# A change to a kernel

A Trainium2 kernel in raw Bass for eight cores. Each change is traced through the code before it is run; then its result is given, and at the end why.

## The inputs

From the reference program:

~~~python
D_MODEL = 1024
BATCH = 8
SEQ = 2048
DEPTH = 2
DEC_BATCH = 128
DEC_SEQ = 8
PAST_LEN = 16384
PAGE_SIZE = 128
LRU_WIDTH = 3 * D_MODEL // 2
LRU_BLOCKS = 8
LRU_BLOCK = LRU_WIDTH // LRU_BLOCKS
LRU_CONV = 4
LRU_C = 8.0
GLA_HEADS = 4
GLA_DK = D_MODEL // (2 * GLA_HEADS)
GLA_DV = D_MODEL // GLA_HEADS
GLA_RANK = 16
GLA_TAU = 16.0
GLA_CHUNK = 64
D_FF = ((8 * D_MODEL // 3 + 127) // 128) * 128
FFN_CONV = 3
NORM_EPS = 1e-6
IN_SIZES = (LRU_WIDTH, LRU_WIDTH, GLA_HEADS * GLA_DK, GLA_HEADS * GLA_DK, GLA_HEADS * GLA_DV,
            GLA_HEADS * GLA_DV, GLA_RANK, D_MODEL, D_MODEL)
N_IN = sum(IN_SIZES)
kernel_name = "hybrid_rglru_gla_convffn_adaln_step"
def setup_inputs(seed: int = 0) -> dict:
    key = jax.random.key(seed)
    ks = iter(jax.random.split(key, 40))
    f32 = jnp.float32
    def nrm(shape, scale=1.0):
        return jax.random.normal(next(ks), shape, f32) * scale
    D = D_MODEL
    a0 = jax.random.uniform(next(ks), (DEPTH, LRU_WIDTH), f32, 0.9, 0.999)
    s = a0 ** (1.0 / LRU_C)
    lam = jnp.log(s) - jnp.log1p(-s)
    return {
        'x_prompt': nrm((BATCH, SEQ, D)),
        'x_sample': nrm((DEC_BATCH, DEC_SEQ, D)),
        'c_prompt': nrm((BATCH, D)),
        'c_sample': nrm((DEC_BATCH, D)),
        'state_lru_h': nrm((DEPTH, DEC_BATCH, LRU_WIDTH)),
        'state_lru_conv': nrm((DEPTH, DEC_BATCH, LRU_CONV - 1, LRU_WIDTH)),
        'state_gla': nrm((DEPTH, DEC_BATCH, GLA_HEADS, GLA_DK, GLA_DV)),
        'state_ffn_conv': nrm((DEPTH, DEC_BATCH, FFN_CONV - 1, D_FF)),
        'ada_w': nrm((DEPTH, D, 6 * D), 0.3 * D ** -0.5),
        'ada_b': nrm((DEPTH, 6 * D), 0.01),
        'norm_mix_g': 1.0 + nrm((DEPTH, D), 0.02),
        'norm_ffn_g': 1.0 + nrm((DEPTH, D), 0.02),
        'w_in': nrm((DEPTH, D, N_IN), D ** -0.5),
        'lru_conv_w': nrm((DEPTH, LRU_CONV, LRU_WIDTH), LRU_CONV ** -0.5),
        'lru_conv_b': nrm((DEPTH, LRU_WIDTH), 0.01),
        'lru_wa': nrm((DEPTH, LRU_BLOCKS, LRU_BLOCK, LRU_BLOCK), LRU_BLOCK ** -0.5),
        'lru_ba': nrm((DEPTH, LRU_WIDTH), 0.01),
        'lru_wx': nrm((DEPTH, LRU_BLOCKS, LRU_BLOCK, LRU_BLOCK), LRU_BLOCK ** -0.5),
        'lru_bx': nrm((DEPTH, LRU_WIDTH), 0.01),
        'lru_lambda': lam,
        'gla_w_lr': nrm((DEPTH, GLA_RANK, GLA_HEADS * GLA_DK), GLA_RANK ** -0.5),
        'gla_b_lr': nrm((DEPTH, GLA_HEADS * GLA_DK), 0.01),
        'gla_norm_g': 1.0 + nrm((DEPTH, GLA_DV), 0.02),
        'w_branch_a': nrm((DEPTH, LRU_WIDTH, D), LRU_WIDTH ** -0.5),
        'w_branch_b': nrm((DEPTH, GLA_HEADS * GLA_DV, D), (GLA_HEADS * GLA_DV) ** -0.5),
        'w_out': nrm((DEPTH, D, D), D ** -0.5),
        'ffn_w_up': nrm((DEPTH, D, 2 * D_FF), D ** -0.5),
        'ffn_conv_w': nrm((DEPTH, FFN_CONV, D_FF), FFN_CONV ** -0.5),
        'ffn_conv_b': nrm((DEPTH, D_FF), 0.01),
        'ffn_w_down': nrm((DEPTH, D_FF, D), D_FF ** -0.5),
        'final_norm_g': 1.0 + nrm((D,), 0.02),
    }
~~~

## The kernel

This version passes the check below. Parts that the changes do not touch are left out, as marked.

~~~python
import numpy as np
from contextlib import ExitStack
import concourse.bass as bass
import concourse.mybir as mybir
from concourse.bass_utils import run_bass_kernel_spmd
F32 = mybir.dt.float32
BF16 = mybir.dt.bfloat16
AF = mybir.ActivationFunctionType
ALU = mybir.AluOpType
MUL, ADD = ALU.mult, ALU.add
NCORES = 8
D = 1024
# ... lines 13 to 22 left out
NMAX = 768
WMAX = 384
BLOCKS = [[(0, 384, 384, 0), (384, 384, 384, 0)],
          [(0, 384, 384, 0), (384, 384, 384, 0)],
          [(0, 256, 256, 0), (256, 384, 256, 128)]]
GN = [768, 768, 640]
NSQ = 2
# ... lines 30 to 47 left out
    def up(self, *key):
        assert key not in self.now, key
        self.n += self.step
        self.now[key] = self.n
        return self.sem, self.step
    def mark(self, *key):
        self.now[key] = self.n
    def at(self, *key):
        if self.book.final:
            return self.sem, self.known[key]
        return self.sem, self.step
class Ring:
    def __init__(self, tiles):
        self.tiles, self.i, self.free, self.place, self.was = tiles, 0, [None] * len(tiles), {}, {}
    def give(self, key, sig, *done):
        self.give_at(self.i % len(self.tiles), key, sig, *done)
        self.i += 1
    def give_at(self, i, key, sig, *done):
        assert key not in self.place, key
        self.place[key] = i
        self.was[key] = self.free[i]
        self.free[i] = (sig, done)
    def of(self, *key):
        return self.tiles[self.place[key]]
    def before(self, *key):
        was = self.was[key]
        return was and was[0].at(*was[1])
class Banks:
    RANGES = {"X": (0, 1, 2), "L": (3, 4), "G": (5, 6, 7), "H": (3, 5, 6, 7), "all": range(8), "out": range(6), "dn": range(4)}
    def __init__(self, tiles):
        self.tiles, self.free, self.place, self.i = tiles, [None] * len(tiles), {}, {}
    def take(self, name, key, sig, *done):
        nums = self.RANGES[name]
        i = self.i.get(name, 0)
        self.i[name] = i + 1
        return self.take_bank(nums[i % len(nums)], key, sig, *done)
    def take_bank(self, i, key, sig, *done):
        was, self.free[i] = self.free[i], (sig, done)
        self.place[key] = i
        return self.tiles[i], was and was[0].at(*was[1])
    def of(self, *key):
        return self.tiles[self.place[key]]
def wait_if(e, was):
    if was:
        e.wait_ge(*was)
# ... lines 93 to 98 left out
def slab_k(t, kc, ncols):
    return t[:, 0:kc * ncols].rearrange("p (k n) -> p k n", n=ncols)
# ... lines 101 to 106 left out
def program(book):
# ... lines 108 to 116 left out
    dada = din("ada_t", (2, 24, 128, 2048))
    dwqv = din("w_qv", (2, 6, 128, 4096))
# ... lines 119 to 140 left out
    with ExitStack() as ctx:
        def sb(name, shape, dt=F32):
            return ctx.enter_context(nc.sbuf_tensor(name, list(shape), dt))
        def sig(name, step=1):
            return Sig(book, ctx, nc, name, step)
# ... lines 146 to 149 left out
        hT = sb("hT", (128, 8, NMAX + 4), BF16)
        U = sb("U", (128, 28 * NMAX), BF16)
        yAT = [U[:, 0:12 * n].rearrange("p (c n) -> p c n", n=n) for n in GN]
        yBT = [U[:, 12 * n:20 * n].rearrange("p (c n) -> p c n", n=n) for n in GN]
# ... lines 154 to 158 left out
        GF = sb("GF", (128, 16 * WMAX), BF16)
        gf_t = [GF[:, i * 2 * WMAX:(i + 1) * 2 * WMAX].bitcast(F32) for i in range(8)]
        xb_t = [sb("xb%d" % i, (128, WMAX), BF16)[:, :] for i in range(6)]
        kes_t = [sb("kes%d" % i, (128, 512), BF16)[:, :] for i in range(2)]
        atm_t = [sb("atm%d" % i, (128, 512), BF16)[:, :] for i in range(2)]
        ONB = sb("ONB", (128, 3 * 1024), BF16)
# ... lines 165 to 170 stand in the diff
        kee = sb("kee", (128, 512), BF16)
        km_t = [sb("km%d" % i, (128, 512), BF16)[:, :] for i in range(2)]
        s0f_t = [GF[:, i * 1024:(i + 1) * 1024].bitcast(F32).rearrange("p (s v) -> p s v", v=256) for i in range(4)]
        qdm_t = [GF[:, 4096 + i * 512:4608 + i * 512].rearrange("p (s t) -> p s t", t=32) for i in range(2)]
        os_t = [GF[:, 5120 + i * 512:5632 + i * 512].bitcast(F32) for i in range(2)] + \
# ... lines 176 to 182 left out
        scT = sb("scT", (128, 8, 17), BF16)
# ... lines 184 to 215 left out
        banks = Banks([ctx.enter_context(nc.psum_tensor("ps%d" % i, [128, 512], F32))[:, :] for i in range(8)])
        konst = sig("konst")
        in_vec, in_c, in_lri, in_wlr = sig("in_vec", 16), sig("in_c", 16), sig("in_lri", 16), sig("in_wlr", 16)
        in_x = [sig("in_x%d" % k, 16) for k in range(8)]
        re_x = [sig("re_x%d" % k, 16) for k in range(8)]
        st_x, st_y = sig("st_x", 16), sig("st_y", 16)
# ... lines 222 to 227 stand in the diff
        set_act, set_dve = sig("set_act"), sig("set_dve")
        mod_pe, mod_dve = sig("mod_pe"), sig("mod_dve")
        nrm_pe, nrm_act, nrm_dve, halo = sig("nrm_pe"), sig("nrm_act"), sig("nrm_dve"), sig("halo")
        gla_pe, gla_act, gla_dve, gla_pool = sig("gla_pe"), sig("gla_act"), sig("gla_dve"), sig("gla_pool")
        lru_pe, lru_act, lru_dve, lru_pool = sig("lru_pe"), sig("lru_act"), sig("lru_dve"), sig("lru_pool")
        mrg_pe, mrg_act, mrg_dve = sig("mrg_pe"), sig("mrg_act"), sig("mrg_dve")
        prj_pe, prj_dve = sig("prj_pe"), sig("prj_dve")
        ffn_pe, ffn_act, ffn_dve = sig("ffn_pe"), sig("ffn_act"), sig("ffn_dve")
        def smp(g):
            return GROUPS[g][2]
        def ntile(g):
            return GROUPS[g][1] + (1 if smp(g) else 0)
        def unit(u):
# ... lines 241 to 248 stand in the diff
            return TA[g].get(u + 1, [])
        def merge_order():
            return [(0, 0), (1, 0), (0, 1), (1, 1)] + [(m, b) for m in range(2, 8) for b in range(2)]
        def heads_s(g, u):
            return SH.get(u, []) if smp(g) else []
# ... lines 254 to 257 left out
            return [(mo, b) for mo in range(5) for b in range(2)] + [(mo, b) for b in range(2) for mo in range(5, 8)]
        def next_norm(l, g):
# ... lines 260 to 265 stand in the diff
        s0fs = Ring([(s0f_t[i], s0_in[i], s0_out[i]) for i in range(4)])
        s0bs = Ring(s0b_t)
        Ts, Ms, Is, Gs, XCs = Ring(l_t[0:4]), Ring(l_t[4:8]), Ring(l_t[8:12]), Ring(l_t[12:16] + l_t[22:23]), Ring(l_t[16:22])
        xps = Ring([l_t[23][:, 0:192], l_t[23][:, 192:384]])
        def place_norm(l, g, which, order=None):
            for (k, b) in order or [(k, b) for b in range(2) for k in range(8)]:
                xbs.give(("sq", l, g, which, b, k), nrm_pe, l, g, which, b, k)
            if which < 2:
                for b in range(2):
                    for k in range(8):
                        gfs.give(("t", l, g, which, b, k), nrm_act, l, g, which, "h", b, k)
                    if BLOCKS[g][b][3]:
                        for k in range(8):
                            gfs.give(("ts", l, g, which, k), nrm_dve, l, g, which, "hs", k)
        def place_slabs(l, g):
            s = 2 * g + l
            order = [2, 1, 0, 3, 4] if s % 2 else [0, 1, 2, 3, 4]
            def put(where, key, sg, *done):
# ... lines 284 to 290 stand in the diff
            put("D", "gl0", lru_pe, "i", 1, 2)
# ... lines 292 to 320 stand in the diff
            place_slabs(l, g)
            for b in range(2):
                for h in range(4):
                    gfs.give(("e1", l, g, b, h), gla_dve, l, g, "cum", b, h)
# ... lines 325 to 342 left out
            for u in range(8):
                for ci in range(3):
                    XCs.give((l, g, u, ci), lru_dve, l, g, "yA", u, ci)
                    xbs.give(("xcb", l, g, u, ci), lru_pe, l, g, "i", u, 2)
                    Ts.give((l, g, u, ci), lru_dve, l, g, "scan", u, ci)
                    Ms.give((l, g, u, ci), lru_dve, l, g, "scan", u, ci)
                    Is.give((l, g, u, ci), lru_dve, l, g, "m1", u, ci)
# ... lines 350 to 363 stand in the diff
                if BLOCKS[g][b][3]:
                    xps.give(("fx", l, g, f), ffn_dve, l, g, "tap0s", f)
# ... lines 366 to 371 stand in the diff
                if g + 1 < NG:
# ... lines 373 to 377 left out
        def proj(e, out, wv, col0, src, c0, w, kc=8):
            for k in range(kc):
# ... lines 380 to 385 stand in the diff
            e.memset(identf, 1.0).then_inc(*konst.up("i0"))
# ... lines 387 to 431 left out
        def act_setup(e):
            e.wait_ge(*konst.at("all"))
            e.wait_ge(*in_c.at("c"))
            e.activation(out=scT[:], in_=cT, func=AF.Silu).then_inc(*set_act.up("sc"))
# ... lines 436 to 453 left out
        def pool_slab(e, name, l, g, src, n):
            t, land = slabs.of(name, l, g)
# ... lines 456 to 490 stand in the diff
                e.wait_ge(*mod_dve.at(l, h, "whole"))
                e.tensor_scalar(out=modT[l][:, 2 * h:2 * h + 2, :], in0=modT[l][:, 2 * h:2 * h + 2, :], scalar1=0.5, scalar2=None,
                                op0=MUL).then_inc(*mod_dve.up(l, h))
            else:
                mod_dve.mark(l, h)
            if h in (7, 19):
                i = 0 if h == 7 else 1
                At, sc_off, gcol = ((A1[l], 8, V_GMIX), (A2[l], 32, V_GFFN))[i]
                e.wait_ge(*mod_dve.at(l, h))
                e.tensor_scalar(out=At[:], in0=modT[l][:, sc_off:sc_off + 8, :], scalar1=1.0, scalar2=None, op0=ADD).then_inc(*mod_dve.up(l, "one", i))
                e.wait_ge(*mod_dve.at(l, "one", i))
                e.tensor_tensor(out=At[:], in0=At[:], in1=bc3(vec[l][:, gcol:gcol + 8], 17), op=MUL).then_inc(*mod_dve.up(l, "fin", i))
# ... lines 503 to 639 left out
        def pe_qk(e, l, g, b, h):
            c0, w = BLOCKS[g][b][0:2]
            for name, freed in (("q", "qd"), ("k", "kd")):
# ... lines 643 to 645 left out
                ps, was = banks.take("GH"[1 - b], (name, l, g, b, h), gla_dve, l, g, freed, b, h)
# ... lines 647 to 694 left out
        def dve_qk(e, l, g, b, h):
# ... lines 696 to 704 left out
            K = banks.of("k", l, g, b, h)
            e.wait_ge(*gla_pe.at(l, g, "k", b, h))
            kd = e.tensor_tensor(out=KD[g][h][:, c0:c0 + w], in0=K[:, :w], in1=E2[:, :w], op=MUL)
            if not sw:
                kd.then_inc(*gla_dve.up(l, g, "kd", b, h))
            else:
                kd.then_inc(*gla_dve.up(l, g, "kd0", h))
# ... lines 712 to 715 left out
                e.tensor_tensor(out=kee[:, 128 * h:128 * h + 128], in0=K[:, pw:w], in1=E2[:, pw:w], op=MUL).then_inc(*gla_dve.up(l, g, "kd", b, h))
# ... lines 717 to 724 left out
        def pe_v(e, l, g, s, t):
            t_, landed_ = slab("v%d" % s, l, g)
            if t == 0:
                e.wait_ge(*landed_)
            wv = slab_k(t_, 8, 512)
            ps, was = banks.take("HG"[s], ("v", l, g, s, t), gla_act, l, g, "v", s, t)
            wait_if(e, was)
            for k in range(8):
                mm = e.matmul(ps, lhsT=hT[:, k, 3 + t * 128:3 + (t + 1) * 128], rhs=wv[:, k, :], start=k == 0, stop=k == 7)
            mm.then_inc(*gla_pe.up(l, g, "v", s, t))
# ... lines 735 to 756 stand in the diff
            AT, was = banks.take("G", ("at", l, g, t), gla_dve, l, g, "atm", t)
            wait_if(e, was)
            KT, was = banks.take("G", ("kt", l, g, t), gla_act, l, g, "kes", t)
# ... lines 760 to 765 left out
            for h in range(4):
                mm = e.matmul(AT[:, 128 * h:128 * h + 128], lhsT=KD[g][h][:, cs], rhs=QD[g][h][:, cs], start=True, stop=True)
            mm.then_inc(*gla_pe.up(l, g, "at", t))
        def act_kes(e, l, g, t):
            wait_if(e, kess.before(l, g, t))
            e.wait_ge(*gla_pe.at(l, g, "kt", t))
            e.copy(out=kess.of(l, g, t), in_=banks.of("kt", l, g, t)[:, 0:256].bitcast(BF16)).then_inc(*gla_act.up(l, g, "kes", t))
        def dve_atm(e, l, g, t):
            wait_if(e, atms.before(l, g, t))
            e.wait_ge(*gla_pe.at(l, g, "at", t))
            m = maskS if t == GROUPS[g][1] else maskP
            e.tensor_tensor(out=v3(atms.of(l, g, t)[:, :], 128), in0=v3(banks.of("at", l, g, t), 128), in1=bcm(m[:], 4),
                            op=MUL).then_inc(*gla_dve.up(l, g, "atm", t))
        def pe_tb(e, l, g, t):
            cs = slice(t * 128, (t + 1) * 128)
            kes, atm = kess.of(l, g, t), atms.of(l, g, t)
            e.wait_ge(*gla_act.at(l, g, "kes", t))
# ... lines 783 to 801 left out
        def dve_S(e, l, g, t):
            S = S32[l]
            for h in range(4):
                KV = banks.of("kv", l, g, t, h // 2)[:, (h % 2) * 256:(h % 2) * 256 + 256]
# ... lines 806 to 811 left out
                e.scalar_tensor_tensor(out=S[:, h, :], in0=S[:, h, :], scalar=scal, in1=KV, op0=MUL, op1=ADD).then_inc(*gla_dve.up(l, g, "S", t, h))
# ... lines 813 to 821 left out
        def act_osq(e, l, g, t):
# ... lines 823 to 826 left out
            for h in range(4):
                if s_tile:
                    O = os_t[h]
                    e.wait_ge(*gla_act.at(l, g, "os", h))
                else:
                    O = banks.of("o", l, g, t, h // 2)[:, (h % 2) * 256:(h % 2) * 256 + 256]
# ... lines 833 to 838 left out
        def act_ors(e, l, g, t):
            po = 12 * (t % 2)
            e.wait_ge(*gla_act.at(l, g, "sq", t, 3))
            e.activation(out=ssq[:, po + 4:po + 8], in_=ssq[:, po:po + 4], func=AF.Ln, scale=1.0 / DV, bias=epsc[:, 0:1]).then_inc(*gla_act.up(l, g, "oln", t))
            e.wait_ge(*gla_act.at(l, g, "oln", t))
            e.activation(out=ssq[:, po + 8:po + 12], in_=ssq[:, po + 4:po + 8], func=AF.Exp, scale=-0.5).then_inc(*gla_act.up(l, g, "ors", t))
        last_sq = [None]
        def dve_on(e, l, g, t):
            po = 12 * (t % 2)
            on = ons.of(l, g, t)
            wait_if(e, ons.before(l, g, t))
            e.wait_ge(*gla_act.at(l, g, "ors", t))
            for h in range(4):
                if t == GROUPS[g][1]:
                    O = os_t[h]
                else:
                    O = banks.of("o", l, g, t, h // 2)[:, (h % 2) * 256:(h % 2) * 256 + 256]
# ... lines 856 to 864 left out
                tr = e.transpose(out=ypv[:, c, :], in_=on[:, c * 128:(c + 1) * 128], identity=identb[:])
            tr.then_inc(*gla_pe.up(l, g, "yt", t))
# ... lines 867 to 873 stand in the diff
            steps = [(h, q) for h in range(4) for q in range(8)]
            def load(h, q):
                t, land, _ = s0fs.of(l, h, q)
                wait_if(e, s0fs.before(l, h, q))
                e.dma_start(out=t, in_=dsg[l, NSQ * q:NSQ * q + NSQ, h].rearrange("s k v -> k s v")).then_inc(*land.up(l, h, q))
            e.wait_ge(*gla_dve.at(l, g, "kd", 1, 3))
            for (h, q) in steps[0:4]:
                load(h, q)
            for i, (h, q) in enumerate(steps):
                sf, _, gone = s0fs.of(l, h, q)
# ... lines 884 to 887 left out
        def pool_sample(e, l, g, h, steps):
            t = GROUPS[g][1]
            kes = kess.of(l, g, t)
            if h == 0 and 0 in steps:
                e.wait_ge(*gla_act.at(l, g, "kes", t))
            if 0 in steps:
                wait_if(e, kms.before(l, h))
                e.tensor_tensor(out=v3(kms.of(l, h), 128), in0=bcm(kes[:, 128 * h:128 * h + 128], 4), in1=bc3(M4[:], 128),
                                op=MUL).then_inc(*gla_pool.up(l, g, "km", h))
            for q in steps:
                sf, land, _ = s0fs.of(l, h, q)
# ... lines 899 to 901 left out
        def pe_sample(e, l, g, h, steps):
# ... lines 903 to 913 left out
            O = banks.of("oS", l, g, h)
            for q in steps:
# ... lines 916 to 918 left out
                for jj in range(NSQ):
                    mm = e.matmul(O[rows, 0:256], lhsT=qdm[:, NSQ * q + jj, :], rhs=s0b[:, jj, :], start=False, stop=True, skip_group_check=True)
# ... lines 921 to 923 left out
                for jj in range(NSQ):
                    mm = e.matmul(KV[:, 256 * jj:256 * jj + 256], lhsT=km[rows, NSQ * (q % 2) + jj, :], rhs=vTM[g][rows, t, h * 256:(h + 1) * 256],
# ... lines 926 to 938 left out
        def dve_sample(e, l, g, h, steps):
            for q in steps:
                sf, land, _ = s0fs.of(l, h, q)
                KV = banks.of("kvS", l, h, q)
# ... lines 943 to 949 left out
        def pe_xl(e, l, g, u):
            g3, b = unit(u)
            c0, w = BLOCKS[g][b][0:2]
            t, landed_ = slab("xl%d" % g3, l, g)
            if b == 0:
                e.wait_ge(*landed_)
            for ci in range(3):
                ps, was = banks.take("X", ("xl", l, g, u, ci), lru_dve, l, g, "conv", u, ci)
                wait_if(e, was)
                proj(e, ps, tiled_view(t, 0, ci, 8), 0, hT, c0, w + 3).then_inc(*lru_pe.up(l, g, "xl", u, ci))
        def pe_gates(e, l, g, u):
            g3, b = unit(u)
            w = BLOCKS[g][b][1]
            ta, _ = slab("xl%d" % g3, l, g)
            tx, _ = slab("gl%d" % g3, l, g)
# ... lines 965 to 967 left out
            for ci in range(3):
                c = 3 * g3 + ci
                prs = [(pi - 7 * g3, k - 3 * g3) for pi, (k, m) in enumerate(LRU_PAIRS) if m == c]
                for name, wv, freed in (("r", wa, "tr"), ("i", wx, "ti")):
                    ps, was = banks.take("L", (name, l, g, u, ci), lru_act, l, g, freed, u, ci)
                    wait_if(e, was)
# ... lines 974 to 986 stand in the diff
        def act_xs(e, l, g, u):
# ... lines 988 to 991 left out
            for ci in range(3):
                c = 3 * g3 + ci
                xp3 = xps.of(l, g, u, ci)[:, 0:176].rearrange("p (j t) -> p j t", t=11)
                wait_if(e, xps.before(l, g, u, ci))
# ... lines 996 to 998 left out
                e.wait_ge(*lru_pe.at(l, g, "xl", u, ci))
# ... lines 1000 to 1002 left out
        def dve_conv(e, l, g, u, chunks=range(3)):
# ... lines 1004 to 1006 left out
            for ci in chunks:
                c = 3 * g3 + ci
                ps = banks.of("xl", l, g, u, ci)
                xc = XCs.of(l, g, u, ci)
                wait_if(e, XCs.before(l, g, u, ci))
# ... lines 1012 to 1059 left out
        def act_exps(e, l, g, u, after=None):
# ... lines 1061 to 1064 left out
            for ci in range(3):
                c = 3 * g3 + ci
                T, M = Ts.of(l, g, u, ci), Ms.of(l, g, u, ci)
# ... lines 1068 to 1073 left out
        def act_sqrt(e, l, g, u):
            w = BLOCKS[g][u % 2][1]
            for ci in range(3):
                M = Ms.of(l, g, u, ci)
                e.activation(out=M[:, :w], in_=M[:, :w], func=AF.Sqrt, scale=-1.0, bias=1.0).then_inc(*lru_act.up(l, g, "sq", u, ci))
        def dve_scan(e, l, g, u, ci):
# ... lines 1080 to 1082 left out
            T, M, I_, G, xc = [r.of(l, g, u, ci) for r in (Ts, Ms, Is, Gs, XCs)]
# ... lines 1084 to 1105 left out
            if b > 0:
                e.wait_ge(*lru_dve.at(l, g, "hs", u - 1, ci))
            elif g > 0:
                e.wait_ge(*lru_dve.at(l, g - 1, "hs", u + 1, ci))
# ... lines 1110 to 1112 left out
            e.tensor_copy(out=HS[l][:, c:c + 1], in_=xc[:, pw - 1:pw]).then_inc(*lru_dve.up(l, g, "hs", u, ci))
# ... lines 1114 to 1116 left out
            e.tensor_tensor(out=yAT[g][:, c, c0:c0 + w], in0=xc[:, :w], in1=G[:, :w], op=MUL).then_inc(*lru_dve.up(l, g, "yA", u, ci))
        def pe_branches(e, l, g):
# ... lines 1119 to 1122 left out
            pe_xl(e, l, g, 0)
            pe_heads(e, l, g, 0)
# ... lines 1125 to 1131 stand in the diff
                    pe_tb(e, l, g, t)
                for t in TN[g].get(u, []):
# ... lines 1134 to 1141 left out
                        pe_v(e, l, g, 0, t)
                    pe_heads(e, l, g, 1)
# ... lines 1144 to 1151 stand in the diff
                    pe_ta(e, l, g, GROUPS[g][1])
                for h in heads_s(g, u):
                    pe_sample(e, l, g, h, range(4))
        def act_branches(e, l, g):
# ... lines 1156 to 1169 left out
            for u in range(8):
# ... lines 1171 to 1193 left out
                elif u == 1:
                    for t in range(3):
                        act_v(e, l, g, 1, t)
                act_sqrt(e, l, g, u)
# ... lines 1198 to 1205 stand in the diff
                    act_kes(e, l, g, GROUPS[g][1])
            if smp(g):
                act_osq(e, l, g, GROUPS[g][1])
                act_ors(e, l, g, GROUPS[g][1])
        def dve_branches(e, l, g):
# ... lines 1211 to 1222 left out
            for u in range(1, 9):
# ... lines 1224 to 1236 left out
                    dve_atm(e, l, g, t)
                for h in heads_s(g, u):
# ... lines 1239 to 1244 stand in the diff
                    dve_sample(e, l, g, h, range(4))
            if smp(g):
# ... lines 1247 to 1249 left out
        def pool_branches(e, l, g):
            def put(name):
# ... lines 1252 to 1262 stand in the diff
                for t in tiles_at(g, u):
# ... lines 1264 to 1271 stand in the diff
                    put("ab0")
                    put("ab1")
                elif u == 7:
                    if not smp(g):
                        put("ab2")
                    put("ab3")
                    put("ab4")
                for h in heads_s(g, u):
# ... lines 1280 to 1290 stand in the diff
                    e.dma_start(out=t[:, 2048:4096], in_=dwmg[l, 1]).then_inc(*land.up("mg01", l, g))
        def sp_branches_out(e, l, g):
            if smp(g):
# ... lines 1294 to 1303 left out
        def pe_G(e, l, g, m, name="all"):
            if m < 2:
                t, landed_ = slab("mg01", l, g)
                off = 2048 * m
            else:
                t, land = scgs.of("mg", l, g, m)
                landed_, off = land.at("mg", l, g, m), 0
            e.wait_ge(*landed_)
            for b in range(2):
                c0, w = BLOCKS[g][b][0:2]
                for i, x in enumerate("AB"):
                    ps, was = banks.take(name, ("g" + x, l, g, m, b), mrg_act, l, g, x, m, b)
                    wait_if(e, was)
                    proj(e, ps, tiled_view(t, off + 1024 * i, 0, 8), 0, hT, 3 + c0, w).then_inc(*mrg_pe.up(l, g, "g" + x, m, b))
        def act_G(e, l, g, m):
            for b in range(2):
                w = BLOCKS[g][b][1]
                for x in "AB":
                    wait_if(e, gfs.before("g" + x, l, g, m, b))
                    e.wait_ge(*mrg_pe.at(l, g, "g" + x, m, b))
                    e.activation(out=gfs.of("g" + x, l, g, m, b)[:, :w], in_=banks.of("g" + x, l, g, m, b)[:, :w],
                                 func=AF.Tanh, scale=0.5).then_inc(*mrg_act.up(l, g, x, m, b))
        def pe_merge(e, l, g):
# ... lines 1327 to 1330 left out
            for (m, b) in merge_order():
                t, landed_ = slab("ab%d" % m, l, g)
                if b == 0:
                    e.wait_ge(*landed_)
# ... lines 1335 to 1337 left out
                wv = tiled_view(t, 0, 0, 12)
                for k in range(12):
                    if m == 0 and k in (0, 9):
                        e.wait_ge(*lru_dve.at(l, g, "yA", (4 if k == 0 else 6) + b, 2))
                    mm = e.matmul(PA[:, :w], lhsT=wv[:, k, :], rhs=yAT[g][:, k, c0:c0 + w], start=k == 0, stop=k == 11)
                mm.then_inc(*mrg_pe.up(l, g, "A", m, b))
                PB, was = banks.take("all", ("B", l, g, m, b), mrg_dve, l, g, "B", m, b)
                wait_if(e, was)
                if m == 0:
                    e.wait_ge(*gla_dve.at(l, g, "yB", ntile(g) - 1 if b else BLOCKS[g][0][2] // 128 - 1))
# ... lines 1348 to 1356 stand in the diff
                    e.wait_ge(*s0fs.of(l, 3, q)[2].at(l, 3, q))
                e.wait_ge(*gla_dve.at(l, g, "on", GROUPS[g][1], 3))
            for m in range(0 if smp(g) else 2, 8):
                act_G(e, l, g, m)
        def dve_merge(e, l, g):
            for (m, b) in merge_order():
                c0, w = BLOCKS[g][b][0:2]
                for x in "AB":
                    gt = gfs.of("g" + x, l, g, m, b)
                    e.wait_ge(*mrg_act.at(l, g, x, m, b))
                    e.wait_ge(*mrg_pe.at(l, g, x, m, b))
                    e.scalar_tensor_tensor(out=gt[:, :w], in0=gt[:, :w], scalar=1.0, in1=banks.of(x, l, g, m, b)[:, :w],
                                           op0=ADD, op1=MUL).then_inc(*mrg_dve.up(l, g, x, m, b))
# ... lines 1370 to 1378 stand in the diff
                pool_slab(e, "ab2", l, g, dwab[l, 2], 2560)
            for m in range(8):
                if m < 6:
# ... lines 1382 to 1389 stand in the diff
                    pool_slab(e, "o%d" % (m - 3), l, g, dwo[l, m - 3], 4096)
            for j in range(2):
                pool_slab(e, "up%d" % j, l, g, dwup[l, j], 4096)
        def dve_resid(e, l, g, name, mo, b, gate_off):
            c0, w, pw, sw = BLOCKS[g][b]
            ps = banks.of(name, l, g, mo, b)
# ... lines 1396 to 1400 left out
            if sw:
# ... lines 1402 to 1405 left out
                e.tensor_tensor(out=v3(tmp, 8), in0=v3(ps[:, pw:w], 8), in1=bc3(modT[l][:, gate_off + mo, 1:17], 8), op=MUL).then_inc(*prj_dve.up(l, g, name, "s", mo))
# ... lines 1407 to 1409 left out
        def pe_out(e, l, g):
            ts = [slab("o%d" % i, l, g) for i in range(2)]
            for t, landed_ in ts:
                e.wait_ge(*landed_)
            for b in range(2):
                c0, w = BLOCKS[g][b][0:2]
                for mo in range(8):
                    ps, was = banks.take("out", ("out", l, g, mo, b), prj_dve, l, g, "out", mo, b)
                    wait_if(e, was)
                    wv = slab_k(ts[mo // 4][0], 8, 512)
                    for k in range(8):
                        if mo == 0:
                            e.wait_ge(*mrg_dve.at(l, g, "add", k, b))
                        mm = e.matmul(ps[:, :w], lhsT=wv[:, k, (mo % 4) * 128:(mo % 4) * 128 + 128], rhs=mrgT[g][:, k, c0:c0 + w], start=k == 0, stop=k == 7)
# ... lines 1424 to 1475 left out
        def pe_up(e, l, g):
            for i, (f, b) in enumerate(up_items()):
                c0, w = BLOCKS[g][b][0:2]
                j, ci = f // 2, f % 2
                t, landed_ = slab("up%d" % j, l, g)
# ... lines 1481 to 1788 left out
def kernel(x_prompt, x_sample, c_prompt, c_sample, state_lru_h, state_lru_conv, state_gla, state_ffn_conv,
# ... lines 1790 to 1821 left out
    def retile(wm):
        wm = np.asarray(wm, f32)
        L, K, M = wm.shape
# ... lines 1825 to 1836 left out
    up = retile(ffn_w_up).reshape(2, 22, 2, 128, 1024).transpose(0, 1, 3, 2, 4)
# ... lines 1838 to 1861 left out
        for g, (t0, nt, smp) in enumerate(GROUPS):
# ... lines 1863 to 1889 left out
        for g, (t0, nt, smp) in enumerate(GROUPS):
# ... lines 1891 to 1903 left out
~~~

## The check

Each version is built for the chip and then run in the instruction-level simulator with its race detector on. The run must end, and the outputs must be finite and agree with the reference within bounds. A version can fail by a data race, a semaphore race, a deadlock, NaN or inf, wrong values, a read of memory that it has not written, or a refusal by the build. The simulator fills memory that was never written with NaN and refuses most reads of bytes that still belong to an earlier tile.

## Change 1, to the kernel above

~~~diff
--- before.py
+++ after.py
@@ -165,6 +165,7 @@
         on_t = [ONB[:, i * 1024:(i + 1) * 1024] for i in range(3)]
         QD = [[R2[:, h * n:(h + 1) * n] for h in range(4)] for n in GN]
         KD = [[R2[:, (4 + h) * n:(5 + h) * n] for h in range(4)] for n in GN]
+        og1_t, modg_t = GF[:, 0:4096], GF[:, 4096:6144]
         scg_t = [R2[:, i * 2048:(i + 1) * 2048] for i in range(3)]
         l_t = [xTf[:, i * WMAX:(i + 1) * WMAX] for i in range(16)] + \
               [R2[:, 6144 + i * 2 * WMAX:6144 + (i + 1) * 2 * WMAX].bitcast(F32) for i in range(8)]
@@ -222,6 +223,7 @@
         in_lc, in_fc = sig("in_lc", 16), sig("in_fc", 16)
         out_lc, out_fc, out_S, out_p = sig("out_lc", 16), sig("out_fc", 16), sig("out_S", 16), sig("out_p", 16)
         landed = [sig("landed%d" % i, 16) for i in range(5)]
+        landed_og, landed_mod = sig("landed_og", 16), sig("landed_mod", 16)
         landed_mg = [sig("landed_mg%d" % i, 16) for i in range(3)]
         s0_in = [sig("s0_in%d" % i, 16) for i in range(4)]
         s0_out = [sig("s0_out%d" % i, 16) for i in range(4)]
@@ -241,8 +243,18 @@
             return u // 2, u % 2
         TA = [{2: [0], 3: [1], 4: [2], 5: [3], 6: [4], 7: [5]}] * 2 + [{2: [0], 3: [1], 4: [2], 5: [3]}]
         TN = [{4: [0], 5: [1], 6: [2], 7: [3], 8: [4, 5]}] * 2 + [{4: [0], 5: [1], 6: [2], 7: [3], 8: [4]}]
-        GATES = [{5: [0], 6: [1]}] * 2 + [{8: [0, 1]}]
+        GATES = [{6: [0], 7: [1]}] * 2 + [{8: [0, 1]}]
         SH = {3: [0], 4: [1], 5: [2], 6: [3]}
+        def og_items(g, u):
+            if smp(g):
+                return [(4 * (u - 2) + cc, b) for cc in range(4) for b in range(2)] if u in (2, 3) else []
+            return [(4 * (u % 2) + cc, u // 2 - 1) for cc in range(4)] if 1 < u < 6 else []
+        def mods_br(l, g, u):
+            if g or u > 5:
+                return []
+            places = ["", "g", "gDDBB", "g", "gCCEE", "g"]
+            h = (8, 10)[l] + sum(len(s) for s in places[:u])
+            return [(h + i, x) for i, x in enumerate(places[u])]
         def tiles_at(g, u):
             return TA[g].get(u, [])
         def next_tile(g, u):
@@ -260,6 +272,8 @@
             return (1, g, 0) if l == 0 else (1, g, 2)
         slabs = Ring([(slab_t[i], landed[i]) for i in range(5)])
         scgs = Ring([(scg_t[i], landed_mg[i]) for i in range(3)])
+        modgs = Ring([(modg_t, landed_mod)])
+        mod_at = {}
         gfs = Ring(gf_t)
         xbs = Ring(xb_t)
         kess, atms, ons, kms, qdms = Ring(kes_t), Ring(atm_t), Ring(on_t), Ring(km_t), Ring(qdm_t)
@@ -284,7 +298,21 @@
                 slabs.give_at(order["ABCDE".index(where)], (key, l, g), sg, l, g, *done)
             if s == 0:
                 for i in range(4):
-                    slabs.give_at(order[i], ("mod", 0, i), mod_pe, 0, 2 * i + 1)
+                    slabs.give_at(order[i], ("mod", 0, 2 * i), mod_pe, 0, 2 * i + 1)
+                    for j in range(2):
+                        mod_at[(0, 2 * i + j)] = (slabs, ("mod", 0, 2 * i), j)
+            def put_mods(u, *names):
+                ms = mods_br(l, g, u)
+                for i, (h, x) in enumerate(ms):
+                    if x == "g" and not names:
+                        modgs.give(("mod", l, h), mod_pe, l, h)
+                        mod_at[(l, h)] = (modgs, ("mod", l, h), 0)
+                    elif x in names and ms[i - 1][1] != x:
+                        slabs.give_at(order["ABCDE".index(x)], ("mod", l, h), mod_pe, l, h + 1)
+                        for j in range(2):
+                            mod_at[(l, h + j)] = (slabs, ("mod", l, h), j)
+            for u in range(6):
+                put_mods(u)
             put("A", "xl0", lru_pe, "i", 1, 2)
             put("B", "q", gla_pe, "q", 1, 3)
             put("C", "k", gla_pe, "k", 1, 3)
@@ -292,29 +320,29 @@
             put("E", "v0", gla_pe, "v", 0, ntile(g) - 1)
             put("E", "xl1", lru_pe, "i", 3, 2)
             put("B", "v1", gla_pe, "v", 1, ntile(g) - 1)
+            put_mods(2, "D", "B")
             put("C", "gl1", lru_pe, "i", 3, 2)
             put("A", "og0", gla_pe, "og", 3, 1)
-            put("D", "og1", gla_pe, "og", 7, 1)
+            if smp(g):
+                put("D", "og1", gla_pe, "og", 7, 1)
             put("B", "xl2", lru_pe, "i", 5, 2)
-            put("A", "gl2", lru_pe, "i", 5, 2)
+            put("A" if smp(g) else "D", "gl2", lru_pe, "i", 5, 2)
+            put_mods(4, "C", "E")
             put("E", "xl3", lru_pe, "i", 7, 2)
             put("C", "gl3", lru_pe, "i", 7, 2)
-            put("D", "mg01", mrg_pe, "gB", 1, 1)
+            put("D" if smp(g) else "A", "mg01", mrg_pe, "gB", 1, 1)
             for m in range(8):
-                put("BADECBAD"[m], "ab%d" % m, mrg_pe, "B", m, 1)
+                put(("BADECBAD" if smp(g) else "BDAECBAD")[m], "ab%d" % m, mrg_pe, "B", m, 1)
             for i in range(2):
                 put("EC"[i], "o%d" % i, prj_pe, "out", 4 * i + 3, 1)
             for j in range(11):
                 put("BADECBADECB"[j], "up%d" % j, ffn_pe, "uv", 2 * j + 1, 1)
             for mo in range(8):
                 put("ADECBADE"[mo], "dn%d" % mo, prj_pe, "dn", mo, 1)
-        MODS = {("mrg", 0, 0): [(0, h) for h in range(8, 20)],
-                ("ffn", 0, 0): [(0, h) for h in range(20, 24)] + [(1, h) for h in range(0, 8)],
-                ("mrg", 1, 0): [(1, h) for h in range(8, 24)]}
+        MODS = {("ffn", 0, 0): [(0, h) for h in range(21, 24)] + [(1, h) for h in range(0, 10)] + [(1, 23)]}
         def mods_at(name, l, g, i, n):
             hs = MODS.get((name, l, g), [])
-            per = -(-len(hs) // n)
-            return hs[i * per:(i + 1) * per]
+            return [m for j, m in enumerate(hs) if j * n // len(hs) == i]
         def place(l, g):
             if l == 0 and g == 0:
                 place_norm(0, 0, 0)
@@ -350,14 +378,15 @@
                     Gs.give((l, g, u, ci), lru_dve, l, g, "yA", u, ci)
                     if BLOCKS[g][u % 2][3]:
                         xps.give((l, g, u, ci), lru_dve, l, g, "conv", u, ci)
+            if not smp(g):
+                for i in range(6 if g else 8):
+                    gfs.free[i] = (gla_pe, (l, g, "og", 7, 1))
             for m in range(8):
                 for b in range(2):
                     for x in "AB":
                         gfs.give(("g" + x, l, g, m, b), mrg_dve, l, g, "add", m, b)
                 if m < 6:
                     scgs.give(("mg", l, g, m + 2), mrg_pe, l, g, "gB", m + 2, 1)
-                for (lm, h) in mods_at("mrg", l, g, m, 8):
-                    scgs.give(("mod", lm, h), mod_pe, lm, h)
             place_norm(l, g, 1)
             for i, (f, b) in enumerate(up_items()):
                 gfs.give(("cv", l, g, f, b), ffn_dve, l, g, "act", f, b)
@@ -366,6 +395,7 @@
             for j in range(12):
                 for (lm, h) in mods_at("ffn", l, g, j, 12):
                     scgs.give(("mod", lm, h), mod_pe, lm, h)
+                    mod_at[(lm, h)] = (scgs, ("mod", lm, h), 0)
             if l == 0:
                 place_norm(1, g, 0, dn_order())
             else:
@@ -380,6 +410,8 @@
                 mm = e.matmul(out[:, :w], lhsT=wv[:, k, col0:col0 + 128], rhs=src[:, k, c0:c0 + w], start=k == 0, stop=k == kc - 1)
             return mm
         def slab(name, l, g):
+            if name == "og1" and not smp(g):
+                return og1_t, landed_og.at(l, g)
             t, land = slabs.of(name, l, g)
             return t, land.at(name, l, g)
         def pool_setup(e):
@@ -456,35 +488,36 @@
             wait_if(e, slabs.before(name, l, g))
             e.dma_start(out=t[:, 0:n], in_=src).then_inc(*land.up(name, l, g))
         def pool_mod_first(e):
-            for i in range(4):
-                t, land = slabs.of("mod", 0, i)
-                e.dma_start(out=t[:, 0:2048], in_=dada[0, 2 * i]).then_inc(*land.up("mod", 0, i, 0))
-                e.dma_start(out=t[:, 2048:4096], in_=dada[0, 2 * i + 1]).then_inc(*land.up("mod", 0, i))
+            for h in range(8):
+                pool_mod(e, 0, h)
         def pool_mod(e, l, h):
-            t, land = scgs.of("mod", l, h)
-            wait_if(e, scgs.before("mod", l, h))
-            e.dma_start(out=t, in_=dada[l, h]).then_inc(*land.up("mod", l, h))
+            ring, key, half = mod_at[(l, h)]
+            t, land = ring.of(*key)
+            if half == 0:
+                wait_if(e, ring.before(*key))
+            e.dma_start(out=t[:, 2048 * half:2048 * half + 2048], in_=dada[l, h]).then_inc(*land.up("mod", l, h))
         def pe_mod(e, l, h, name="all"):
-            if (l, h) == (0, 0):
+            pe_mods(e, l, [h], name)
+        def pe_mods(e, l, hs, name):
+            if hs[0] == 0 and l == 0:
                 e.wait_ge(*set_act.at("sc"))
-            if l == 0 and h < 8:
-                t, land = slabs.of("mod", 0, h // 2)
-                e.wait_ge(*land.at("mod", 0, h // 2))
-                wv = slab_k(t[:, 2048 * (h % 2):2048 * (h % 2) + 2048], 8, 256)
-            else:
-                t, land = scgs.of("mod", l, h)
-                e.wait_ge(*land.at("mod", l, h))
-                wv = slab_k(t, 8, 256)
-            ps, was = banks.take(name, ("mod", l, h), mod_dve, l, h)
+            ps, was = banks.take(name, ("mods", l, hs[0]), mod_dve, l, hs[-1])
             wait_if(e, was)
-            pv = ps[:, 0:34].rearrange("p (m s) -> p m s", s=17)
-            for mi in range(2):
-                for k in range(8):
-                    mm = e.matmul(pv[:, mi, :], lhsT=wv[:, k, mi * 128:(mi + 1) * 128], rhs=scT[:, k, :], start=k == 0, stop=k == 7)
-            mm.then_inc(*mod_pe.up(l, h))
+            for i, h in enumerate(hs):
+                ring, key, half = mod_at[(l, h)]
+                t, land = ring.of(*key)
+                e.wait_ge(*land.at("mod", l, key[2] if ring is not slabs else key[2] + 1))
+                wv = slab_k(t[:, 2048 * half:2048 * half + 2048], 8, 256)
+                pv = ps[:, 34 * i:34 * i + 34].rearrange("p (m s) -> p m s", s=17)
+                mod_in[(l, h)] = pv, hs[-1]
+                for mi in range(2):
+                    for k in range(8):
+                        mm = e.matmul(pv[:, mi, :], lhsT=wv[:, k, mi * 128:(mi + 1) * 128], rhs=scT[:, k, :], start=k == 0, stop=k == 7)
+                mm.then_inc(*mod_pe.up(l, h))
+        mod_in = {}
         def dve_mod(e, l, h):
-            pv = banks.of("mod", l, h)[:, 0:34].rearrange("p (m s) -> p m s", s=17)
-            e.wait_ge(*mod_pe.at(l, h))
+            pv, last = mod_in[(l, h)]
+            e.wait_ge(*mod_pe.at(l, last))
             e.tensor_tensor(out=modT[l][:, 2 * h:2 * h + 2, :], in0=pv, in1=bc3(vec[l][:, V_ADAB + 2 * h:V_ADAB + 2 * h + 2], 17),
                             op=ADD).then_inc(*mod_dve.up(l, h, "whole"))
             if 8 <= h < 12:
@@ -735,22 +768,21 @@
         def act_v(e, l, g, s, t):
             e.wait_ge(*gla_pe.at(l, g, "v", s, t))
             e.copy(out=vTM[g][:, t, s * 512:(s + 1) * 512], in_=banks.of("v", l, g, s, t)).then_inc(*gla_act.up(l, g, "v", s, t))
-        def pe_og(e, l, g, s):
-            t_, landed_ = slab("og%d" % s, l, g)
-            e.wait_ge(*landed_)
-            for cc in range(4):
-                for b in range(2):
-                    c0, w = BLOCKS[g][b][0:2]
-                    ps, was = banks.take("G", ("og", l, g, 4 * s + cc, b), gla_act, l, g, "og", 4 * s + cc, b)
-                    wait_if(e, was)
-                    proj(e, ps, slab_k(t_, 8, 512), cc * 128, hT, 3 + c0, w).then_inc(*gla_pe.up(l, g, "og", 4 * s + cc, b))
-        def act_og(e, l, g, s):
-            for cc in range(4):
-                for b in range(2):
-                    c0, w = BLOCKS[g][b][0:2]
-                    e.wait_ge(*gla_pe.at(l, g, "og", 4 * s + cc, b))
-                    e.activation(out=yBT[g][:, 4 * s + cc, c0:c0 + w], in_=banks.of("og", l, g, 4 * s + cc, b)[:, :w],
-                                 func=AF.Silu).then_inc(*gla_act.up(l, g, "og", 4 * s + cc, b))
+        def pe_og(e, l, g, items):
+            for (c, b) in items:
+                t_, landed_ = slab("og%d" % (c // 4), l, g)
+                if c % 4 == 0 and b == 0:
+                    e.wait_ge(*landed_)
+                c0, w = BLOCKS[g][b][0:2]
+                ps, was = banks.take("G", ("og", l, g, c, b), gla_act, l, g, "og", c, b)
+                wait_if(e, was)
+                proj(e, ps, slab_k(t_, 8, 512), c % 4 * 128, hT, 3 + c0, w).then_inc(*gla_pe.up(l, g, "og", c, b))
+        def act_og(e, l, g, items):
+            for (c, b) in items:
+                c0, w = BLOCKS[g][b][0:2]
+                e.wait_ge(*gla_pe.at(l, g, "og", c, b))
+                e.activation(out=yBT[g][:, c, c0:c0 + w], in_=banks.of("og", l, g, c, b)[:, :w],
+                             func=AF.Silu).then_inc(*gla_act.up(l, g, "og", c, b))
         def pe_ta(e, l, g, t):
             cs = slice(t * 128, (t + 1) * 128)
             s_tile = t == GROUPS[g][1]
@@ -867,7 +899,7 @@
         def dve_yB(e, l, g, t):
             ypv = banks.of("yt", l, g, t).bitcast(BF16).rearrange("p (c t) -> p c t", t=128)
             e.wait_ge(*gla_pe.at(l, g, "yt", t))
-            e.wait_ge(*gla_act.at(l, g, "og", 7, 1))
+            e.wait_ge(*gla_act.at(l, g, "og", 7, 0 if t * 128 < BLOCKS[g][0][1] else 1))
             yb = yBT[g][:, 0:8, t * 128:(t + 1) * 128]
             e.tensor_tensor(out=yb, in0=ypv, in1=yb, op=MUL).then_inc(*gla_dve.up(l, g, "yB", t))
         def sp_sample(e, l, g):
@@ -974,13 +1006,13 @@
                     for ii, (pi, k) in enumerate(prs):
                         mm = e.matmul(ps[:, :w], lhsT=wv[:, pi, :], rhs=xbs.of("xcb", l, g, u, k)[:, :w], start=ii == 0, stop=ii == len(prs) - 1)
                     mm.then_inc(*lru_pe.up(l, g, name, u, ci))
-        def pe_gl(e, l, g, u):
+        def pe_gl(e, l, g, u, chunks):
             g3, b = unit(u)
             c0, w = BLOCKS[g][b][0:2]
             t, landed_ = slab("gl%d" % g3, l, g)
-            if b == 0:
+            if b == 0 and 0 in chunks:
                 e.wait_ge(*landed_)
-            for ci in range(3):
+            for ci in chunks:
                 ps, was = banks.take("L", ("gl", l, g, u, ci), lru_act, l, g, "ge", u, ci)
                 wait_if(e, was)
                 proj(e, ps, tiled_view(t, 0, ci, 8), 0, hT, 3 + c0, w).then_inc(*lru_pe.up(l, g, "gl", u, ci))
@@ -1125,7 +1157,7 @@
             pe_lr(e, l, g, 1)
             pe_xl(e, l, g, 1)
             for u in range(8):
-                pe_gl(e, l, g, u)
+                pe_gl(e, l, g, u, range(1 if og_items(g, u - 1)[3:] and not smp(g) else 0, 3))
                 for h in heads_s(g, u - 1):
                     pe_sample(e, l, g, h, range(4, 8))
                 for t in tiles_at(g, u):
@@ -1144,8 +1176,12 @@
                 elif u == 1:
                     for t in range(ntile(g)):
                         pe_v(e, l, g, 1, t)
-                elif u < 4:
-                    pe_og(e, l, g, u - 2)
+                pe_og(e, l, g, og_items(g, u)[:3])
+                if mods_br(l, g, u):
+                    pe_mods(e, l, [h for h, _ in mods_br(l, g, u)], "L")
+                if og_items(g, u) and not smp(g):
+                    pe_gl(e, l, g, u + 1, [0])
+                pe_og(e, l, g, og_items(g, u)[3:])
                 for m in GATES[g].get(u, []):
                     pe_G(e, l, g, m, "G")
                 if smp(g) and u == 3:
@@ -1198,8 +1234,7 @@
                 if u == 1:
                     for t in range(3, ntile(g)):
                         act_v(e, l, g, 1, t)
-                elif 1 < u < 4:
-                    act_og(e, l, g, u - 2)
+                act_og(e, l, g, og_items(g, u))
                 for m in GATES[g].get(u, []):
                     act_G(e, l, g, m)
                 if smp(g) and u == 3:
@@ -1239,6 +1274,8 @@
                     dve_qdm(e, l, g, h)
                 if u < 7:
                     dve_conv(e, l, g, u + 1)
+                for h, _ in mods_br(l, g, u):
+                    dve_mod(e, l, h)
                 if smp(g) and u == 3:
                     dve_atm(e, l, g, GROUPS[g][1])
                 for h in heads_s(g, u):
@@ -1252,11 +1289,18 @@
                 src, n = {"v": (dwqv, 4096), "og": (dwqv, 4096), "xl": (dwxl, 3968), "gl": (dwgl, 3968), "ab": (dwab, 2560)}[name[:-1]]
                 i = int(name[-1]) + {"v": 2, "og": 4}.get(name[:-1], 0)
                 pool_slab(e, name, l, g, src[l, i], n)
+            def mods(u, places):
+                for h, x in mods_br(l, g, u):
+                    if x in places:
+                        pool_mod(e, l, h)
             pool_xcb(e, l, g, 0)
             put("xl1")
             pool_xcb(e, l, g, 1)
             put("v1")
             put("gl1")
+            if not smp(g):
+                e.wait_ge(*gla_dve.at(l, g, "kd", 1, 3))
+            mods(1, "g")
             for u in range(1, 8):
                 for h in heads_s(g, u - 1):
                     pool_sample(e, l, g, h, range(4, 8))
@@ -1264,8 +1308,11 @@
                     pool_Sb(e, l, g, t)
                 if u == 1:
                     put("og0")
-                    put("og1")
-                elif u == 3:
+                    if smp(g):
+                        put("og1")
+                    else:
+                        e.dma_start(out=og1_t, in_=dwqv[l, 5]).then_inc(*landed_og.up(l, g))
+                elif u == 3 and g > 0:
                     put("xl3")
                     put("gl3")
                 elif u == 5:
@@ -1280,11 +1327,16 @@
                     pool_sample(e, l, g, h, range(4))
                 if u < 7:
                     pool_xcb(e, l, g, u + 1)
-                if u == 1:
+                mods(u + 1, "BCDE")
+                mods(u + 1, "g")
+                if u == (1 if g else 2):
                     put("xl2")
-                elif u == 2:
+                if u == 2:
                     put("gl2")
-                elif u == 3:
+                if u == 4 and g == 0:
+                    put("xl3")
+                    put("gl3")
+                if u == (3 if smp(g) else 4):
                     t, land = slabs.of("mg01", l, g)
                     wait_if(e, slabs.before("mg01", l, g))
                     e.dma_start(out=t[:, 0:2048], in_=dwmg[l, 0]).then_inc(*land.up("mg01", l, g, 0))
@@ -1348,9 +1400,6 @@
                 proj(e, PB, tiled_view(t, 1536, 0, 8), 0, yBT[g], c0, w).then_inc(*mrg_pe.up(l, g, "B", m, b))
                 if b == 1 and m < 6:
                     pe_G(e, l, g, m + 2)
-                if b == 1:
-                    for (lm, h) in mods_at("mrg", l, g, m, 8):
-                        pe_mod(e, lm, h)
         def act_merge(e, l, g):
             if smp(g):
                 for q in range(4, 8):
@@ -1370,9 +1419,6 @@
                 e.wait_ge(*mrg_dve.at(l, g, "B", m, b))
                 e.tensor_tensor(out=mrgT[g][:, m, c0:c0 + w], in0=gfs.of("gA", l, g, m, b)[:, :w], in1=gfs.of("gB", l, g, m, b)[:, :w],
                                 op=ADD).then_inc(*mrg_dve.up(l, g, "add", m, b))
-                if b == 1:
-                    for (lm, h) in mods_at("mrg", l, g, m, 8):
-                        dve_mod(e, lm, h)
         def pool_merge(e, l, g):
             e.wait_ge(*gla_pe.at(l, g, "oS", 3, 7) if smp(g) else gla_pe.at(l, g, "o", GROUPS[g][1] - 1, 3))
             if smp(g):
@@ -1382,8 +1428,6 @@
                     t, land = scgs.of("mg", l, g, m + 2)
                     wait_if(e, scgs.before("mg", l, g, m + 2))
                     e.dma_start(out=t, in_=dwmg[l, m + 2]).then_inc(*land.up("mg", l, g, m + 2))
-                for (lm, h) in mods_at("mrg", l, g, m, 8):
-                    pool_mod(e, lm, h)
                 if m < 3:
                     pool_slab(e, "ab%d" % (m + 5), l, g, dwab[l, m + 5], 2560)
                 elif m < 5:
~~~

### Trace

1. Hunks in order.
- `og1_t = GF[:, 0:4096]` and `modg_t = GF[:, 4096:6144]` are new views of GF, and `landed_og`, `landed_mod` are two new DMA semaphores.
- GATES moves from u 5, 6 to 6, 7 for groups 0 and 1. `og_items` and `mods_br` are new schedules.
- `modgs` is a ring of one tile, and `mod_at` maps (l, h) to ring, key and half.
- Placement: mod slabs in D, B, C, E. og1 leaves the slabs outside the sample group, gl2 goes to D, mg01 to A, and the ab letters change. MODS keeps only the ffn list.
- `gfs.free` is overwritten. `pe_mods` puts up to five mods in one bank. `pe_og`, `act_og` and `pe_gl` take item lists.
- `dve_yB` waits on og 7,0 or 7,1. Pool puts move, and the merge mods are removed.

2. Are all mods still produced once? `places` has 1, 5, 1, 5, 1 entries for u 1..5. Layer 0: h 8; 9..13; 14; 15..19; 20. Layer 1 starts at 10 and ends at 22. The ffn list adds (0,21..23), (1,0..9), (1,23), and the setup does (0,0..7). All 48 are covered. For 14 items and n=12, `j * n // len(hs)` gives 0,0,1,2,3,4,5,6,6,7,8,9,10,11, none lost. (1,7) is index 10, slot 8, inside the ffn phase before layer 1.

3. Slab halves. At u=2 in layer 0, `ms` is (9,g),(10,D),(11,D),(12,B),(13,B). `ms[i - 1][1] != x` gives slots for 10 and 12, released by mod_pe 11 and 13. The PE waits on `key[2] + 1`, the second landing. Two DMAs share a semaphore, but the wait asks for the total of both, and the Trainium skill's DMA page says that only the full count means landed. The setup's eight mods follow the same form, from slots with no earlier user.

4. One bank for five mods: 5 * 34 = 170 of 512 columns. Each `start` clears only bits over the bank (the skill's PSUM page), and every group is finished before the next starts, so data stay. The DVE waits for `last`, so it never reads while the PE writes that bank. The bank is released by mod_dve of `hs[-1]`. `mod_in` is filled by the PE's code before the DVE's needs it, in the same order that `banks.of` already requires.

5. GF overlap. The gf tiles are 768 bf16 columns: og1 covers tiles 0..5 (tile 5 in part), modg tiles 5..7. The e1 and E2 users end with kd, and Pool does `e.wait_ge(*gla_dve.at(l, g, "kd", 1, 3))` before both first DMAs. Any later reader of those tiles would be in lines 325 to 342, which are left out. The next writers are the gates: `gfs.free[i] = (gla_pe, (l, g, "og", 7, 1))`. og (7,1) is the last item at u=5, in `[3:]`, after `pe_mods` of h 20, and matmuls complete in order. So tiles 6 and 7 are also free. With g=1 there is no modg, and six tiles suffice. In g=2 og1 stays in a slab, so the s0f and qdm views are untouched.

6. Does Pool's new wait on kd 1,3 block what leads to it? Heads 1 run in the PE's u=0 block. v0, xl1, v1 and gl1 are issued first, and xcb 0 and 1 are done. Pool's xcb 2 follows the wait, and is needed by gates 2. The DVE lines 1211 to 1222 are left out, but kd 1,3 has no visible need of unit 2.

7. Does the later xl2 deadlock? For g=0 Pool issues it after xcb 3 and waits for mod_pe 13, which the PE does at the end of u=2. The placement of `pe_xl` is left out. If unit 4 ran at PE u=2 before the mods, this would hang. Slab E settles it: xl1 follows v0 in slab E, so xl1 can land only after the v0 matmuls of the u=0 block. No xl can follow those within u=0, so unit 2 runs at u=1, and the loop projects unit u+1. Unit 4 is then at PE u=3, after mods 2. Likewise unit 6 is at u=5 and xl3 is issued at Pool u=4 after mod_pe 19.

8. gl slabs. `pe_gl(u + 1, [0])` runs at u = 2..5, and the next iteration starts at 1 for exactly units 3..6. Unit 4's first chunk at u=3 needs gl2 in D: Pool u=2, behind mod_pe 11. Unit 6's needs gl3 in C: Pool u=4, behind mod_pe 17. The landed wait goes with `0 in chunks`.

9. modg turns: h 8, 9, 14, 15, 20 are given and issued in that order. Pool waits for mod_pe 8 at its u=1, after xcb 2. PE mods 1 need only h 8. Pool's D and B loads wait for gates 1 and v1, both before mods 1. At Pool u=3, C and E wait for gates 3, fed by xcb 3 at Pool u=2. No cycle.

10. L banks: mods, then gl chunk 0 on the other bank, then chunk 1 on the mods' bank, waiting for dve_mod(u). dve_mod follows `dve_conv(u+1)`, which needs xl u+1, early in PE u. A remaining question is whether og's first three G banks at u=4 need a DVE release later than dve_mod(u). The og loop was at u=2, 3, and G gates ran at u=5, 6. The printed DVE order puts atm before the mods; the on and yB positions, lines 1224 to 1236, are left out. No cycle is visible.

11. yB: in groups 0 and 1, with t < 3 it waits og (7,0). ACT issues c 0..3 then 4..7 of block 0 at u=2 and 3, so all eight chunks are covered, since ACT is FIFO. t=3 begins at column 384 and takes (7,1). In g=2 the items run b inside c, so (7,0) is also last for block 0. ACT's block 1 writes touch other columns.

12. Tail slots: mg01 in A waits og 3,1, done in PE u=4, and is issued at Pool u=4; G gates use it at u=6, 7. ab1 in D follows gl2, and ab2 in A follows mg01, released at PE u=7. Pool's Sb at u=7 precedes that put, so nothing hangs. ab5, ab6, ab7 end in B, A, D as before, so up0 and up1 match. The removed merge mods take placement, DMA, matmul and DVE parts together.

13. Weighing: no fault was found in printed lines. The riskiest access is the DMA of og1 and modg into GF, closed by the kd 1,3 wait before and the `gfs.free` override after. The residual risks are hang-shaped, in the left-out DVE order, or a race in unseen GF readers. The forecast is a pass.

Verdict before the run: it passes the check (chance of passing: 79 in 100).

### Result

The version passed the check. It also gave the right result on a Trainium2 chip.

## Why change 1 passed

A near version failed with a data race:

~~~text
PsumBankConflict: PSUM bank conflict (core 0): DVE READ(ps3) and the earlier PE WRITE(ps3) both use PSUM bank 3, partitions 0-31, and nothing orders them: the earlier instruction is PE instruction #750 and engine DVE is only synchronized with PE instructions through #686.
Prior Instruction I-942 :  PE Matmult out=[dt.float32@ps3_set+153:[[512, 128], [1, 17]]] in=[dt.bfloat16@scT_set+119:[[136, 128], [1, 17]], dt.bfloat16@slab1_set+3968:[[4096, 128], [1, 128]]] start_tensor_calc=False stop_tensor_calc=True tile_size=(128, 128) tile_position=(0, 0)  update:S[mod_pe]++1
[cut]
~~~

From that version to this one:

~~~diff
--- before.py
+++ after.py
@@ -509,14 +509,14 @@
                 e.wait_ge(*land.at("mod", l, key[2] if ring is not slabs else key[2] + 1))
                 wv = slab_k(t[:, 2048 * half:2048 * half + 2048], 8, 256)
-                mod_in[(l, h)] = ps[:, 34 * i:34 * i + 34].rearrange("p (m s) -> p m s", s=17)
+                pv = ps[:, 34 * i:34 * i + 34].rearrange("p (m s) -> p m s", s=17)
+                mod_in[(l, h)] = pv, hs[-1]
                 for mi in range(2):
                     for k in range(8):
-                        mm = e.matmul(mod_in[(l, h)][:, mi, :], lhsT=wv[:, k, mi * 128:(mi + 1) * 128], rhs=scT[:, k, :],
-                                      start=k == 0, stop=k == 7)
+                        mm = e.matmul(pv[:, mi, :], lhsT=wv[:, k, mi * 128:(mi + 1) * 128], rhs=scT[:, k, :], start=k == 0, stop=k == 7)
                 mm.then_inc(*mod_pe.up(l, h))
         mod_in = {}
         def dve_mod(e, l, h):
-            pv = mod_in[(l, h)]
-            e.wait_ge(*mod_pe.at(l, h))
+            pv, last = mod_in[(l, h)]
+            e.wait_ge(*mod_pe.at(l, last))
             e.tensor_tensor(out=modT[l][:, 2 * h:2 * h + 2, :], in0=pv, in1=bc3(vec[l][:, V_ADAB + 2 * h:V_ADAB + 2 * h + 2], 17),
                             op=ADD).then_inc(*mod_dve.up(l, h, "whole"))
~~~

The easiest place to break was `pe_mods`, which puts up to five mods in one PSUM bank: `ps[:, 34 * i:34 * i + 34]`. Before the change each mod took its own bank, so waiting for its own matmuls was enough. Now `e.wait_ge(*mod_pe.at(l, last))`, with `last` being `hs[-1]`, holds the DVE until the whole batch is written. The next PE user of the bank waits for `mod_dve, l, hs[-1]`.

The near version waited for `mod_pe.at(l, h)` only. Its message names a PE write at `ps3+153`. That is 34*4 + 17, the second half of the fifth mod, and `scT_set+119` is k = 7, so #750 is the batch's last matmul. With `slab1_set+3968` it fits h = 13 of layer 0. The DVE was synchronized through #686. The gap of 64 is four mods of 16 matmuls, so the read is likely that of h = 9, the batch's first mod.

The columns are disjoint. The deciding rule is in the message (same bank, partitions 0-31, unordered) and in the Trainium skill's PSUM page: two engines may not use one bank and quadrant at once, whatever the addresses. The lines that differ, `pv, last = mod_in[(l, h)]` and its wait, remove exactly this.

The trace in hindsight. The forecast was right. Step 4 decided it: "The DVE waits for `last`, so it never reads while the PE writes that bank", which is the fault of the near version. Step 13 ranked the GF loads as riskiest; the near run points to the shared bank.

Recounts hold: 170 columns, 14 ffn items over 12 slots, 48 mods.

Steps 5, 6 and 10 rested partly on left-out lines (later GF readers, the DVE order); step 7 inferred where `pe_xl` runs. The pass settles their doubts about a hang or an unordered access in the simulator, and the chip run gave the right result.

To carry over. When several matmul groups that had a PSUM bank each are packed into one bank, check that every reader on another engine waits for the last write of the whole batch, not only for its own columns, and that the bank's release follows the last read.
